# A change to a kernel

A Trainium2 kernel in raw Bass. Each change is traced through the code before it is run; then its result is given, and at the end why.

## The inputs

From the reference program:

~~~python
D_MODEL = 1024
BATCH = 1
SEQ = 256
DEPTH = 2
DEC_BATCH = 8
DEC_SEQ = 4
PAST_LEN = 256
PAGE_SIZE = 128
POOL_WIDTH = D_MODEL // 4
POOL_WINDOWS = (2, 4, 8, 16)
POOL_GROUPS = len(POOL_WINDOWS)
POOL_GROUP_WIDTH = POOL_WIDTH // POOL_GROUPS
POOL_BUF = max(POOL_WINDOWS) - 1
CONV_WIDTH = D_MODEL // 4
CONV_K = 31
CONV_BUF = CONV_K - 1
ATT_HEADS = 4
ATT_HEAD_DIM = D_MODEL // 8
ATT_WIDTH = ATT_HEADS * ATT_HEAD_DIM
ROT_DIM = ATT_HEAD_DIM // 4
ROPE_THETA = 500000.0
MOBA_BLOCK = 256
MOBA_TOPK = 3
MOBA_QUERY_ROWS = 128
MIX_WIDTH = POOL_WIDTH + CONV_WIDTH + ATT_WIDTH
IN_WIDTH = POOL_WIDTH + 2 * CONV_WIDTH + 3 * ATT_WIDTH
N_MEM = 256
MEM_HEADS = 4
MEM_HEAD_DIM = D_MODEL // MEM_HEADS
D_FF = ((8 * D_MODEL // 3 + 127) // 128) * 128
EPS = 1e-6
kernel_name = 'hybrid_pool_conv_moba_decoder_step'
~~~

The reference program's inputs, by name, type and shape:

~~~text
x_prompt: float32 [1, 256, 1024]
x_sample: float32 [8, 4, 1024]
cache_att_k: float32 [2, 20, 128, 4, 128]
cache_att_v: float32 [2, 20, 128, 4, 128]
cache_mem_k: float32 [2, 8, 256, 4, 256]
cache_mem_v: float32 [2, 8, 256, 4, 256]
state_pool: float32 [2, 8, 15, 256]
state_conv: float32 [2, 8, 30, 256]
page_table: int32 [8, 2]
mem_prompt: float32 [1, 256, 1024]
ln_ffn1: float32 [2, 1024]
w_ffn1_in: float32 [2, 1024, 5632]
w_ffn1_out: float32 [2, 2816, 1024]
ln_mix: float32 [2, 1024]
w_in: float32 [2, 1024, 2304]
pool_w: float32 [2, 4, 64, 64]
pool_scale: float32 [2, 256]
conv_dw_w: float32 [2, 31, 256]
conv_dw_b: float32 [2, 256]
conv_ln_g: float32 [2, 256]
conv_ln_b: float32 [2, 256]
conv_pw_w: float32 [2, 256, 256]
conv_pw_b: float32 [2, 256]
att_q_norm: float32 [2, 128]
att_k_norm: float32 [2, 128]
w_out: float32 [2, 1024, 1024]
ln_cross: float32 [2, 1024]
ln_mem: float32 [2, 1024]
w_cq: float32 [2, 1024, 1024]
w_ckv: float32 [2, 1024, 2048]
cq_norm: float32 [2, 256]
ck_norm: float32 [2, 256]
w_co: float32 [2, 1024, 1024]
ln_ffn2: float32 [2, 1024]
w_ffn2_in: float32 [2, 1024, 5632]
w_ffn2_out: float32 [2, 2816, 1024]
~~~

## The kernel

This version passes the check below. Parts that the changes do not touch are left out, as marked.

~~~python
from contextlib import ExitStack
import numpy as np
import concourse.bass as bass
from concourse import mybir
F32 = mybir.dt.float32
F32R = mybir.dt.float32r
I32 = mybir.dt.int32
ACT = mybir.ActivationFunctionType
ALU = mybir.AluOpType
AX = mybir.AxisListType
P = 128
D_MODEL, SEQ, DEPTH, SAMPLES, NEW, PAST, PAGE = 1024, 256, 2, 8, 4, 256, 128
TS = SAMPLES * NEW
T = SEQ + TS
KD = D_MODEL // P
D_FF = ((8 * D_MODEL // 3 + 127) // 128) * 128
KF = D_FF // P
POOL_W, CONV_W, HEADS, DH = 256, 256, 4, 128
ATT_W = HEADS * DH
WINDOWS = (2, 4, 8, 16)
PBUF, CONV_K = max(WINDOWS) - 1, 31
CBUF = CONV_K - 1
N_MEM, MDH = 256, 256
PAGES = PAST // PAGE
ROPE_DIM, THETA = DH // 4, 500000.0
# ... lines 26 to 30 left out
SHIFTS, LANES = 4, 32
TAP_GROUPS = (CONV_K + SHIFTS - 1) // SHIFTS
BLOCKS = CONV_W // LANES
XS = SEQ + SHIFTS * (TAP_GROUPS - 1)
COLS = {}
# ... lines 36 to 39 left out
N_CONST = _at
# ... lines 41 to 48 left out
EARLY_PARAMS = ("ln_ffn1", "ln_mix", "ln_cross", "ln_mem", "ln_ffn2")
# ... lines 50 to 61 stand in the diff
_u = _t = 0
for _name, _nu, _nt in (("f1in", KF, KF), ("f1out", 12, 4), ("win", 9, 0),
# ... lines 64 to 67 left out
        UNITS[_name] = _u
    TURNS.setdefault(_name, []).extend(range(_t, _t + _nt))
# ... lines 70 to 76 stand in the diff
FIRST = 0
WIN_USED = {2: 8, 4: 9}
WIN_TURN = {0: 0, 1: 1, 6: 2, 7: 3, 8: 4}
CKV_USED = 10
USED = 26
UNIT = 2048
OUT_PARTS = (8, 8, KF - 16)
def shape_constants():
# ... lines 85 to 96 left out
    inv, first = np.zeros((P, 2), np.float32), np.zeros((P, 2, max(WINDOWS)), np.float32)
    for g, win in enumerate(WINDOWS):
# ... lines 99 to 103 left out
    half = ROPE_DIM // 2
# ... lines 105 to 116 left out
def trunk_kernel(nc, a, o):
    with ExitStack() as ctx:
# ... lines 119 to 128 left out
        raw = sb("raw_weights", [2, UNIT])
        w_hi = sb("w_hi", [2, UNIT], F32R)
        w_lo = sb("w_lo", [2, UNIT], F32R)
        x = sb("x_residual", [KD, T])
        const = sb("shape_consts", [N_CONST])
# ... lines 134 to 145 left out
        pages = nc.alloc_sbuf_tensor_at("pages", [1, SAMPLES * PAGES], I32, offset=region(SAMPLES * PAGES))
# ... lines 147 to 159 left out
        y_hi = at("y_hi", [KD, T], F32R, y_at)
        y_lo = at("y_lo", [KD, T], F32R, y_at + 4 * KD * T)
# ... lines 162 to 169 left out
        norm_r = sb("norm_r", [T])
        kv_at = region(2 * 2048)
        mem_kv = at("mem_kv", [2, 2, D_MODEL], F32, kv_at)
        att_kv = at("att_kv", [2, PAGES, ATT_W], F32, kv_at)
        rows_in = at("rows_in", [2, 2, D_MODEL], F32, kv_at)
# ... lines 175 to 177 left out
        conv_acc = at("conv_acc", [2, T], F32, kv_at + 8192 + 16 * T)
# ... lines 179 to 193 left out
        g_hi = at("g_hi", [KF, T], F32R, arena)
        g_lo = at("g_lo", [KF, T], F32R, arena + 4 * KF * T)
# ... lines 196 to 203 left out
        v_t = az("v_t", [HEADS, T])
# ... lines 205 to 223 left out
        y_rows = at("y_rows", [3, D_MODEL], F32, y_at)
        assert cursor[0] <= nc.sbuf_usable_end, (cursor[0], nc.sbuf_usable_end)
        G = ctx.enter_context(nc.psum_tensor("pairs", [P, 2, 2, 512], F32))
        M = ctx.enter_context(nc.psum_tensor("fixed", [P, 4, 512], F32))
        SCORES, STAT, OUTS, NEWS, CX_OUTS = 0, 1, 2, 3, 1
        CONV_SUMS = (STAT, OUTS)
        def sem(name):
            return ctx.enter_context(nc.semaphore(name))
        raw_landed = [sem(f"raw_landed{i}") for i in range(2)]
        hi_ready, lo_ready, unit_used = sem("hi_ready"), sem("lo_ready"), sem("unit_used")
        acc_ready, acc_free = sem("acc_ready"), sem("acc_free")
        ident_landed, const_landed, rows_landed, pages_landed = (sem(n) for n in ("ident_landed", "const_landed", "rows_landed", "pages_landed"))
# ... lines 236 to 241 stand in the diff
        sq_ready, stat_ready, root_ready, h_ready = (sem(n) for n in ("sq_ready", "stat_ready", "root_ready", "h_ready"))
        gate_scaled, silu_ready, g_ready = sem("gate_scaled"), sem("silu_ready"), sem("g_ready")
        x_rounded, m_rounded = sem("x_rounded"), sem("m_rounded")
        gate_ready, zsq_ready, rq_ready, z_normed, z_done = (
            sem(n) for n in ("gate_ready", "zsq_ready", "rq_ready", "z_normed", "z_done"))
        mixer_idle, mixer_params, states_in = sem("mixer_idle"), sem("mixer_params"), sem("states_in")
# ... lines 248 to 263 left out
        conv_done, ln_sum, ln_centred, ln_sq, ln_var, ln_root, ln_out, conv_silu = (
            sem(n) for n in ("conv_done", "ln_sum", "ln_centred", "ln_sq", "ln_var", "ln_root", "ln_out", "conv_silu"))
        y_ready, m_ready, mk_sq, mk_root, mk_ready = (
            sem(n) for n in ("y_ready", "m_ready", "mk_sq", "mk_root", "mk_ready"))
        rows_ready, sample_rows_ready, final_landed = sem("rows_ready"), sem("sample_rows_ready"), sem("final_landed")
        final_turned = sem("final_turned")
# ... lines 270 to 278 left out
        def par(L, name, k=0):
            r = PROWS[name][0] + k
            return prm_all[:, L, r:r + 1]
# ... lines 282 to 301 left out
        def spread_q(dve, att):
            for d in range(1 if att else 2):
                src = (M[:, :, 0:TS].rearrange("p h (b t) -> p b h t", t=NEW) if att else
                       ap(z, d * T + SEQ, [[NEW, SAMPLES], [2 * T, HEADS], [1, NEW]]))
                last = dve.tensor_copy(diagonal(d), src)
# ... lines 307 to 313 left out
        def normalise_probs(dve, L, exp_sem, exp_value, tile, parts, done):
            dve.wait_ge(exp_sem, exp_value)
            dve.reciprocal(sm(48, 8), sm(24, 8))
            dve.drain()
# ... lines 318 to 338 stand in the diff
                    m, q = divmod(prev - UNITS[name], 3)
# ... lines 340 to 351 left out
        def by_quadrants(u):
            return 2 <= u % N_UNITS - UNITS["win"] <= 5
        def parts(u, half, n):
# ... lines 355 to 365 stand in the diff
                if UNITS[f] <= u < UNITS[f] + 12:
                    return OUT_PARTS[(u - UNITS[f]) % 3]
            return 8
# ... lines 369 to 376 stand in the diff
            return att_h[:, slot - 4] if slot >= 4 else (att_v2 if slot >= 2 else att_kv)[:, slot % 2]
# ... lines 378 to 432 left out
        def _(sp):
# ... lines 434 to 437 left out
            for half, (x_sem, w_sem) in enumerate(((x_first_landed, first_half_landed), (x_landed, raw_landed[0]))):
                s, k = slice(half * D_MODEL // 2, (half + 1) * D_MODEL // 2), slice(half * KD // 2, (half + 1) * KD // 2)
                sp.dma_start(rows_in[:, 0, :, s], x_rows[:, :, s]).then_inc(x_sem, 16)
                if half == 0:
                    sp.dma_start(x_sample_rows, a["x_sample"].rearrange("b t d -> (b t) d")).then_inc(x_sem, 16)
                for g in range(2):
                    sp.dma_start(first_raw[:, k, g, :], first_in[:, k, g, :]).then_inc(w_sem, 16)
# ... lines 445 to 469 stand in the diff
                    for n, nk in enumerate(OUT_PARTS):
                        load(L, 0, UNITS[name] + 3 * m + n, v[L, m, :, 8 * n:8 * n + nk, :], nk)
            def win(L):
                by_cols = a["w_in"].rearrange("l (k p) (m c) -> l m p k c", p=P, c=256)
                for n, (kind, m) in enumerate(WIN_UNITS):
                    if kind == "cols":
                        load(L, 0, UNITS["win"] + n, by_cols[L, m])
                    else:
                        c0 = 3 * 256 + (ATT_W if kind == "k" else 0)
                        rows = a["w_in"][L, 4 * m * P:4 * (m + 1) * P, c0:c0 + ATT_W].rearrange("(k p) c -> p k c", p=P)
                        load(L, 0, UNITS["win"] + n, rows, c=ATT_W)
# ... lines 481 to 483 left out
                    load(L, 0, UNITS[name] + n, v[L, m])
# ... lines 485 to 500 stand in the diff
                ffn_in(L, "f1in", a["w_ffn1_in"])
# ... lines 502 to 504 left out
                for n in range(2):
# ... lines 506 to 514 stand in the diff
                    rows, cols = slice(4 * (n % 2) * P, 4 * (n % 2 + 1) * P), slice(n // 2 * 512, (n // 2 + 1) * 512)
                    load(L, 0, UNITS["ckv"] + n, a["w_ckv"][L, rows, cols].rearrange("(k p) c -> p k c", p=P), c=512)
# ... lines 517 to 529 stand in the diff
            pool.memset(eps, EPS).then_inc(fills_done, 1)
            pool.memset(diag[:, :, :, :], 0.0).then_inc(fills_done, 1)
            pool.memset(pool_w[:, :, :], 0.0).then_inc(fills_done, 1)
            pool.wait_ge(pages_landed, 16)
            load_params(pool, LATE_PARAMS, rows_landed)
# ... lines 535 to 541 stand in the diff
                    return pool.tensor_tensor(out, a, b, ALU.add)
# ... lines 543 to 545 left out
                first = cc("inv_first").rearrange("p (c t) -> p c t", c=2)[:, c, :]
# ... lines 547 to 591 left out
                for name, tile in (("att_k", k_tok), ("att_v", v_tok)):
# ... lines 593 to 623 left out
        def _(act):
            def copy(out, in_):
# ... lines 626 to 632 stand in the diff
                else:
# ... lines 634 to 651 stand in the diff
                act.activation(norm_r[:, :], M[:, STAT, 0:T], ACT.Sqrt, bias=eps, scale=1.0 / D_MODEL).then_inc(root_ready, 1)
            def ffn(L, first, fin, fout):
# ... lines 654 to 665 left out
                after = (L, 1) if fout == "f1out" else (L + 1, 0)
# ... lines 667 to 674 left out
                if fout == "f1out":
                    split(L, 0, u0 + 12)
                elif L + 1 < DEPTH:
                    split(L + 1, 0, 0)
                if after[0] < DEPTH:
                    norm_in(*after, 3)
            def sample_rows(m):
                act.wait_ge(final_turned, m + 1)
                copy(y_rows[0:TS, 2, 2 * m * P:2 * (m + 1) * P], M[0:TS, 2 * (m % 2) + 1, 0:2 * P]).then_inc(sample_rows_ready, 1)
            def memory_squares():
                act.wait_ge(mem_landed, 16)
# ... lines 686 to 688 left out
                act.activation(sm(3, 2), sm(1, 2), ACT.Sqrt, bias=eps, scale=1.0 / D_MODEL).then_inc(mem_sq, 1)
# ... lines 690 to 706 stand in the diff
                    copy(out, G[:, t % 2, 0, :]).then_inc(kt_half, 1)
                def att_keys(b):
# ... lines 709 to 711 left out
                    act.wait_ge(acc_ready, passed(L, 0, t))
# ... lines 713 to 841 left out
                for j in range(2):
# ... lines 843 to 846 left out
                    act.wait_ge(acc_ready, passed(L, 0, t))
                    copy(y_hi[:, 4 * j:4 * j + 4, 0:SEQ].rearrange("p (e k) t -> p e k t", e=2),
                         G[:, t % 2, :, :].rearrange("p e (k t) -> p e k t", k=2)).then_inc(cx_hi, 1)
                for n in range(4):
                    split(L, 0, UNITS["co"] + n + 1)
                    if n > 0:
# ... lines 853 to 859 stand in the diff
                return dve.tensor_tensor(out, in0, in1, op)
            def stt(out, in0, scalar, in1, op0, op1):
                return dve.scalar_tensor_tensor(out, in0, scalar, in1, op0, op1)
            def split(L, i, u, halves=range(2)):
                n = chunks_of(u) * 128
# ... lines 865 to 872 stand in the diff
                    if k < n and items[k][0] is not None:
                        items[k][0]()
                    if 1 <= k <= n:
                        _, src, hi, lo = items[k - 1]
                        dve.tensor_copy(hi, src)
                    if k >= 2:
                        _, src, hi, lo = items[k - 2]
# ... lines 880 to 883 left out
            def norm_in(L, n, m):
                rows_lo(L, n, m)
                if m > 0:
                    squares_sum(L, n, m)
            def rows_lo(L, n, m):
                for k in (2 * m, 2 * m + 1):
                    dve.wait_ge(x_rounded, L * 32 + 8 * n + k + 1)
                    stt(h_lo[:, k, :], x[:, k, :], par(L, NORMS[n], k), h_hi[:, k, :].bitcast(F32), ALU.mult, ALU.subtract).then_inc(h_ready, 1)
# ... lines 892 to 902 left out
            def scaled(out, in_):
                return tt(out, in_, ap(norm_r, 0, [[0, 2], [1, T]]), ALU.mult)
            def free(ins):
                return ins.then_inc(acc_free, 1)
            def acc(L, t, i=0):
                dve.wait_ge(acc_ready, passed(L, i, t))
                return G[:, t % 2, :, :]
            def residual(L, t, m, scale):
                pair = acc(L, t)
                free(stt(x[:, 2 * m:2 * m + 2, :], pair[:, :, 0:T], scale, x[:, 2 * m:2 * m + 2, :], ALU.mult, ALU.add))
            def ffn(L, which, fin, fout):
# ... lines 914 to 934 left out
                after = (L, 1) if fout == "f1out" else (L + 1, 0)
                for m in range(4):
                    for n in range(3 * m + 1, 3 * m + 4):
# ... lines 938 to 941 left out
                        if m > 0 and n == 3 * m + 1:
                            if after[0] < DEPTH:
                                norm_in(*after, m - 1)
                            else:
                                final_rows(m - 1)
                        if L == 0 and fout == "f1out" and n == 2:
# ... lines 948 to 958 stand in the diff
                dve.drain()
                for c in range(2):
                    dve.tensor_scalar(rows_in[:, 1, c, :], rows_in[:, 1, c, :], sm(3 + c), None, ALU.mult).then_inc(mem_norm, 1)
# ... lines 962 to 965 left out
            def final_rows(m):
                dve.wait_ge(final_turned, m + 1)
                dve.tensor_copy(y_rows[:, 0:2, 2 * m * P:2 * (m + 1) * P], M[:, 2 * (m % 2), :].rearrange("p (c d) -> p c d", c=2)
                                ).then_inc(rows_ready, 1)
            dve.sem_inc(acc_free, 2)
# ... lines 971 to 976 stand in the diff
                    ins = dve.tensor_copy(x[:, :, SEQ:T], bank[:, 0:KD * TS].rearrange("p (k t) -> p k t", k=KD))
                elif n == 5:
# ... lines 979 to 982 left out
                if n == 4:
# ... lines 984 to 991 stand in the diff
                    for m in range(2, 4):
                        rows_lo(L, 0, m)
# ... lines 994 to 996 left out
                dve.wait_ge(const_landed, 16)
# ... lines 998 to 1011 left out
                free(dve.drain())
                dve.memset(tap_cols[P - LANES:P, (TAP_GROUPS - 1) * BLOCKS:], 0.0)
                def unit_lo(n):
                    split(L, 0, UNITS["win"] + n + 1)
                    if n == 0:
                        norm_root(L, 1)
# ... lines 1018 to 1025 stand in the diff
                dve.drain()
# ... lines 1027 to 1032 left out
                for c in range(2):
                    last = dve.tensor_copy(conv_new(c)[:, :, CBUF:], fresh[:, 2 + c, :].rearrange("p (b t) -> p b t", b=SAMPLES))
# ... lines 1035 to 1078 left out
                tt(rope_tmp[:, :, :], M[:, 0:2, 0:T], sin2, ALU.mult)
                dve.drain()
# ... lines 1081 to 1093 stand in the diff
                    out = ap(probs, 2 * j * 384, [[384, 2], [256, 2], [1, P]])
                    tt(out, blocks, causal4, ALU.add)
# ... lines 1096 to 1104 left out
                for c in range(2):
                    last = stt(conv_acc[:, c, :], M[:, STAT, 0:T], -1.0 / CONV_W, conv_acc[:, c, :], ALU.mult, ALU.add)
                last.then_inc(ln_centred, 1)
                def value_tokens(c):
                    n = P if c < 2 else TS
                    dve.tensor_copy(v_tok[0:n, c, :], acc(L, TURNS["tok"][c])[0:n, 1, :]).then_inc(toks_taken, 1)
                def tokens_free(c):
                    dve.wait_ge(keys_taken, L * 3 + c + 1)
                    free(dve.drain())
# ... lines 1114 to 1116 left out
                tt(sprobs[:, PAST:], M[:, NEWS, 0:TS], cc("own"), ALU.add)
                dve.drain()
# ... lines 1119 to 1129 stand in the diff
                dve.wait_ge(s_turned, L * 2 + 1)
                spread_p(dve)
                dve.tensor_copy(new_probs_t[0:TS, :], M[0:TS, SCORES, PAST:PAST + ROWS]).then_inc(s_probs_t, 1)
                value_tokens(2)
# ... lines 1134 to 1149 stand in the diff
                free(dve.tensor_copy(pstate[0:CBUF, 1, :], pair[0:CBUF, 1, 256:512]))
# ... lines 1151 to 1269 left out
                def prompt_rows(j):
                    pair = acc(L, TURNS["cx_o"][j]).rearrange("p e (k t) -> p e k t", k=2)
                    hi = y_hi[:, 4 * j:4 * j + 4, 0:SEQ].rearrange("p (e k) t -> p e k t", e=2)
                    lo = y_lo[:, 4 * j:4 * j + 4, 0:SEQ].rearrange("p (e k) t -> p e k t", e=2)
                    dve.wait_ge(cx_hi, L * 2 + j + 1)
                    free(tt(lo, pair, hi.bitcast(F32), ALU.subtract))
                    return dve.drain()
# ... lines 1277 to 1294 left out
        def _(pe):
            def mm(out, lhsT, rhs, start=True, stop=True, **kw):
                return pe.matmul(out, lhsT, rhs, start=start, stop=stop, **kw)
# ... lines 1298 to 1300 left out
            def unit(L, i, u, pair, rhs, first=True, last=True, nk=8, k0=0, tokens=T, wait=None):
                for k in range(nk):
                    if k % (nk // 2) == 0:
                        pe.wait_ge(lo_ready, half_value(L, i, u, k // (nk // 2)) + 4)
                    if wait is not None:
                        wait(k0 + k)
                    r_hi, r_lo = rhs(k0 + k)
# ... lines 1308 to 1316 stand in the diff
                for k in range(2):
                    ins = mm(M[:, STAT, 0:T], ones[:, :], x_squares[:, k, :], k == 0, k == 1)
# ... lines 1319 to 1323 left out
            def ffn(L, which, n, fin, fout):
                def pair_in(i):
                    for j in range(2):
                        pair = take(L, TURNS[fin][j], i)
                        unit(L, i, UNITS[fin] + j, pair, h, wait=h_wait(L, n))
# ... lines 1329 to 1332 left out
                    pair_in(i)
# ... lines 1334 to 1339 stand in the diff
                        if q == 0 and m > 0 and fout == "f2out" and L + 1 == DEPTH:
# ... lines 1341 to 1348 stand in the diff
                pe.wait_ge(mem_norm, 2)
# ... lines 1350 to 1354 left out
            def final_turn(L, m):
                pe.wait_ge(acc_free, passed(L, 0, TURNS["f2out"][m]))
                if m > 1:
                    pe.wait_ge(rows_ready, m - 1)
                    pe.wait_ge(sample_rows_ready, m - 1)
                for c in range(3):
                    n = P if c < 2 else TS
                    for e in range(2):
                        at_e = (c % 2) * 2 * P + e * P
                        ins = turn(M[0:n, 2 * (m % 2) + c // 2, at_e:at_e + P], x[:, 2 * m + e, c * P:c * P + n])
                ins.then_inc(final_turned, 1)
# ... lines 1366 to 1389 left out
            for L in range(DEPTH):
# ... lines 1391 to 1404 left out
                def win(n):
                    pair = take(L, TURNS["win"][WIN_TURN[n]])
                    unit(L, 0, UNITS["win"] + n, pair, h, wait=h_wait(L, 1))
                    if n == 0:
                        norm(L, 1)
                def four_chunks(n, banks, first):
                    u = UNITS["win"] + n
                    for k in range(4):
                        if k % 2 == 0:
                            pe.wait_ge(lo_ready, half_value(L, 0, u, k // 2) + 4)
                        r_hi, r_lo = h(k + (0 if first else 4))
# ... lines 1416 to 1424 stand in the diff
                    for hd in range(HEADS):
                        ins = mm(M[head_rows(hd), SCORES, 0:PAST], diag[:, 0, b * HEADS + hd, :], att_kt[:, b % 2, hd, :],
                                 b == 0, b == SAMPLES - 1, skip_group_check=True)
# ... lines 1428 to 1438 stand in the diff
                    att_turned(b + 2)
                win(0)
# ... lines 1441 to 1461 left out
                pe.wait_ge(z_normed, L + 1)
# ... lines 1463 to 1470 stand in the diff
                        for hd in range(HEADS):
# ... lines 1472 to 1504 left out
                att_scores(SAMPLES - 2)
# ... lines 1506 to 1513 stand in the diff
                        hd = 2 * j + e
                        turn(pair[:, e, 0:P], probs[:, hd, 0:P])
# ... lines 1516 to 1521 stand in the diff
                ins.then_inc(ln_var, 1)
# ... lines 1523 to 1603 left out
                def ckv(n):
# ... lines 1605 to 1607 left out
                    for k in range(4):
                        if k % 2 == 0:
                            pe.wait_ge(lo_ready, half_value(L, 0, u, k // 2) + 4)
                        s = slice(k * 512, (k + 1) * 512)
                        row, first, last = 4 * (n % 2) + k, n % 2 == 0 and k == 0, n % 2 == 1 and k == 3
# ... lines 1613 to 1621 stand in the diff
                    for half in range(2):
                        pair = take(L, TURNS["mem_k"][2 * b + half])
                        for q in range(4):
                            for c in range(2):
                                hd = 4 * half + q
                                col = 256 * (q % 2) + P * c
# ... lines 1628 to 1755 left out
    ins = {key[3:]: nc.dram_tensor(key, a.shape, _mybir.dt.from_np(a.dtype), kind="ExternalInput").ap() for key, a in arrays.items()}
# ... lines 1757 to 1760 left out
~~~

## The check

Each version is built for the chip and then run in the instruction-level simulator with its race detector on. The run must end, and the outputs must be finite and agree with the reference within bounds. A version can fail by a data race, a semaphore race, a deadlock, NaN or inf, wrong values, a read of memory that it has not written, or a refusal by the build. The simulator fills memory that was never written with NaN and refuses most reads of bytes that still belong to an earlier tile.

## Change 1, to the kernel above

~~~diff
--- before.py
+++ after.py
@@ -50,12 +50,12 @@
 LATE_PARAMS = tuple(_n for _n in PROWS if _n not in EARLY_PARAMS)
 N_EARLY = sum(PROWS[_n][1] for _n in EARLY_PARAMS)
 N_LATE = N_PROWS - N_EARLY
-START_ORDER = (5, 0, 1, 4, 2, 3)
+START_ORDER = (5, 0, 4, 1, 2, 3)
 CX_ORDER = []
 for _n in range(4):
     CX_ORDER += ["mem_k"] * 4
 CX_ORDER += ["mkt", "mkt", "cx_s", "cx_s", "cx_pt", "cx_pt", "cx_o", "cx_o"]
-MIX_ORDER = (["state_in"] + ["win"] * 2 + ["q", "k"] + ["win", "win", "att_k", "win", "att_k"] + ["att_s"] * 2 + ["att_k"] * 6
+MIX_ORDER = (["state_in"] + ["win"] * 2 + ["q", "k"] + ["win", "win", "att_k", "att_k", "win"] + ["att_s"] * 2 + ["att_k"] * 6
              + ["att_pt"] * 2 + ["tok"] * 3 + ["pool", "state_out"] + ["att_o"] * 2 + ["pw"])
 WIN_UNITS = (("cols", 1), ("cols", 2), ("q", 0), ("q", 1), ("k", 0), ("k", 1), ("cols", 0), ("cols", 7), ("cols", 8))
 UNITS, TURNS = {}, {}
@@ -70,7 +70,6 @@
     _u += _nu
     _t += _nt
 N_UNITS = _u
-RING_UNITS = N_UNITS + N_UNITS % 2
 N_TURNS = _t
 assert N_TURNS % 2 == 0
 QUADS = ATT_W // 128
@@ -236,6 +235,7 @@
         mem_turned, mem_taken = sem("mem_turned"), sem("mem_taken")
         act_rows_landed = sem("act_rows_landed")
         mem_landed, x_landed = sem("mem_landed"), sem("x_landed")
+        last_summed, last_added = sem("last_summed"), sem("last_added")
         x_first_landed, first_half_landed = sem("x_first_landed"), sem("first_half_landed")
         fills_done, start_turned, start_taken = sem("fills_done"), sem("start_turned"), sem("start_taken")
         mem_sq, mem_norm = sem("mem_squared"), sem("mem_normed_s")
@@ -318,21 +318,23 @@
             for h in range(HEADS):
                 for c, s in enumerate(parts):
                     dve.tensor_scalar(tile[:, h, s], tile[:, h, s], sm(48 + 2 * h + c), None, ALU.mult).then_inc(done, 1)
+        def slot(L, u):
+            return (u + L * N_UNITS) % 2
         def raw_value(L, i, u):
-            per_layer = RING_UNITS // 2 - (u % 2) * (RING_UNITS - N_UNITS)
-            return 32 * (L * per_layer + i + u // 2 + 1)
+            past = sum((N_UNITS + 1 - slot(l, slot(L, u))) // 2 for l in range(L))
+            return 32 * (past + i + u // 2 + 1)
         def half_value(L, i, u, half):
-            return L * (2 * RING_UNITS) + i * 4 + (2 * u + half + 1)
-        def half_inc(u, half):
-            return 1 + (2 * (RING_UNITS - N_UNITS) if (u == N_UNITS - 1 and half) else 0)
+            return L * (2 * N_UNITS) + i * 4 + (2 * u + half + 1)
         def turn_value(L, i, t):
             return L * N_TURNS + i * 2 + (t + 1)
         def passed(L, i, t):
             return turn_value(L, i, t) + 2
         def release(u):
             prev = u - 2
-            if prev < 0:
+            if prev == -1:
                 return "turn", -1
+            if prev < -1:
+                return "unit", CKV_USED + 8 + 7 - USED
             for name in UNITS:
                 nu = {"f1out": 12, "f2out": 12}.get(name)
                 if nu and UNITS[name] <= prev < UNITS[name] + nu:
@@ -355,11 +357,11 @@
             if not by_quadrants(u):
                 return [slice(half * n, half * n + n)]
             return [slice(half * n + k * ATT_W, half * n + (k + 1) * ATT_W) for k in range(2)]
-        def loaded(tile, u, s):
-            cols = tile[:, u % 2, s]
+        def loaded(tile, L, u, s):
+            cols = tile[:, slot(L, u), s]
             return cols.rearrange("p (h j r) -> p h j r", h=HEADS, j=QUADS) if by_quadrants(u) else cols
-        def laid_out(tile, u, s):
-            cols = tile[:, u % 2, s]
+        def laid_out(tile, L, u, s):
+            cols = tile[:, slot(L, u), s]
             return cols.rearrange("p (j h r) -> p h j r", h=HEADS, j=QUADS) if by_quadrants(u) else cols
         def chunks_of(u):
             for f in ("f1out", "f2out"):
@@ -369,8 +371,14 @@
         def kv_slot(n):
             return n % 2 + (2 if n >= SAMPLES and n % 4 >= 2 else 0)
         def page_slot(n):
-            if n >= SAMPLES + 4:
+            if n in (6, 7):
+                return n
+            if SAMPLES <= n < SAMPLES + 2:
+                return 6 + n - SAMPLES
+            if SAMPLES + 4 <= n < SAMPLES + 6:
                 return n - SAMPLES
+            if SAMPLES + 6 <= n:
+                return n % 2
             return kv_slot(n)
         def page_tile(n):
             slot = page_slot(n)
@@ -445,25 +453,25 @@
             def load(L, i, u, src, nk=8, gates=False, c=256):
                 sp.wait_ge(lo_ready, half_value(L, i, u, 1))
                 sp.sem_inc(sp_passed, 1)
-                dst = raw[:, u % 2, 0:nk * 256]
+                dst = raw[:, slot(L, u), 0:nk * 256]
                 if gates:
                     dst = dst.rearrange("p (k g c) -> p k g c", g=2, c=P)
                     for g in range(2):
-                        sp.dma_start(dst[:, :, g, :], src[:, :, g, :]).then_inc(raw_landed[u % 2], 16)
+                        sp.dma_start(dst[:, :, g, :], src[:, :, g, :]).then_inc(raw_landed[slot(L, u)], 16)
                 else:
-                    sp.dma_start(dst.rearrange("p (k c) -> p k c", c=c), src).then_inc(raw_landed[u % 2], 32)
+                    sp.dma_start(dst.rearrange("p (k c) -> p k c", c=c), src).then_inc(raw_landed[slot(L, u)], 32)
             def ffn_in(L, name, w):
                 v = w.rearrange("l (k p) (g m c) -> l m p k g c", p=P, g=2, c=P)
                 for j in range(2):
                     if L > 0 or UNITS[name] + j > 0:
                         load(L, FIRST, UNITS[name] + j, v[L, j], gates=True)
-                if L == 0 and name == "f1in":
-                    sp.dma_start(const[:, P:], a["shape_constants"][:, P:]).then_inc(const_landed, 16)
-                    sp.dma_start(rows_in[:, 1, :, :], a["mem_prompt"].rearrange("o (c p) d -> p (o c) d", p=P)).then_inc(mem_landed, 16)
-                    sp.dma_start(pages[:, :], a["page_table"].rearrange("(o b) c -> o (b c)", o=1)).then_inc(pages_landed, 16)
                 with sp.Fori(1, KF // 2) as i:
                     for j in range(2):
                         load(L, i, UNITS[name] + j, v[L, i * 2 + j], gates=True)
+                if L == 0 and name == "f1in":
+                    sp.dma_start(rows_in[:, 1, :, :], a["mem_prompt"].rearrange("o (c p) d -> p (o c) d", p=P)).then_inc(mem_landed, 16)
+                    sp.dma_start(const[:, P:], a["shape_constants"][:, P:]).then_inc(const_landed, 16)
+                    sp.dma_start(pages[:, :], a["page_table"].rearrange("(o b) c -> o (b c)", o=1)).then_inc(pages_landed, 16)
             def ffn_out(L, name, w):
                 v = w.rearrange("l (k p) (m c) -> l m p k c", p=P, c=256)
                 for m in range(4):
@@ -485,16 +493,16 @@
             def cached_pages(L, order):
                 of = None
                 for n in order:
-                    b = n - SAMPLES
                     if n % SAMPLES != of:
                         of = n % SAMPLES
                         numbers = page_numbers(sp, of)
-                    if b < 2:
-                        sp.wait_ge(acc_ready, passed(L, 0, TURNS["att_k"][n - 2]))
-                    elif b < 4:
+                    if n in (6, 7, SAMPLES + 4, SAMPLES + 5):
+                        sp.wait_ge(acc_ready, passed(L, 0, TURNS["win"][WIN_TURN[8]]))
+                    elif n in (SAMPLES + 2, SAMPLES + 3):
                         sp.wait_ge(score_done, L * (2 * SAMPLES) + SAMPLES)
                     else:
-                        sp.wait_ge(acc_ready, passed(L, 0, TURNS["win"][WIN_TURN[8]]))
+                        last = {SAMPLES: 6, SAMPLES + 1: 7, SAMPLES + 6: 4, SAMPLES + 7: 5}.get(n, n - 2)
+                        sp.wait_ge(acc_ready, passed(L, 0, TURNS["att_k"][last]))
                     sp.sem_inc(sp_passed, 1)
                     load_pages(sp, L, n, numbers)
             for L in range(DEPTH):
@@ -506,9 +514,9 @@
                     load(L, 0, UNITS["wout"] + n, by_cols[L, n])
                 if L == 0:
                     sp.wait_ge(pages_landed, 16)
-                cached_pages(L, (2,))
+                cached_pages(L, (2, 3))
                 load(L, 0, UNITS["wout"] + 2, by_cols[L, 2])
-                cached_pages(L, (3, 4, 12, 5, 13, 6, 14, 7, 15, 8, 9, 10, 11))
+                cached_pages(L, (6, 7, 4, 12, 5, 13, 14, 15, 8, 9, 10, 11))
                 load(L, 0, UNITS["wout"] + 3, by_cols[L, 3])
                 square(L, "cq", a["w_cq"], range(4))
                 for n in range(8):
@@ -517,13 +525,18 @@
                 square(L, "co", a["w_co"], range(4))
                 ffn_in(L, "f2in", a["w_ffn2_in"])
                 ffn_out(L, "f2out", a["w_ffn2_out"])
-            for m in range(4):
+            def prompt_rows(s):
+                sp.dma_start(o["y_prompt"].rearrange("o (c p) d -> p (o c) d", p=P)[:, :, s], y_rows[:, 0:2, s]).then_inc(final_landed, 16)
+            for m in range(3):
                 s = slice(2 * m * P, 2 * (m + 1) * P)
                 sp.wait_ge(rows_ready, m + 1)
-                sp.dma_start(o["y_prompt"].rearrange("o (c p) d -> p (o c) d", p=P)[:, :, s], y_rows[:, 0:2, s]).then_inc(final_landed, 16)
+                prompt_rows(s)
                 sp.wait_ge(sample_rows_ready, m + 1)
                 sp.dma_start(o["y_sample"].rearrange("b t d -> (b t) d")[:, s], y_rows[0:TS, 2, s]).then_inc(final_landed, 16)
-            sp.wait_ge(final_landed, 128)
+            for e in range(2):
+                sp.wait_ge(rows_ready, 4 + e)
+                prompt_rows(slice((6 + e) * P, (7 + e) * P))
+            sp.wait_ge(final_landed, 144)
         @block.gpsimd
         def _(pool):
             pool.memset(ones[:, :], 1.0).then_inc(fills_done, 1)
@@ -535,7 +548,7 @@
             pool.dma_start(o["s_pool"][:, :, 0:PBUF - NEW, :], a["state_pool"][:, :, NEW:PBUF, :]).then_inc(carry_landed, 16)
             pool.dma_start(o["s_conv"][:, :, 0:CBUF - NEW, :], a["state_conv"][:, :, NEW:CBUF, :]).then_inc(carry_landed, 16)
             pool.wait_ge(fills_done, 4)
-            pool.wait_ge(start_taken, 6)
+            pool.wait_ge(start_taken, 4)
             pool.wait_ge(const_landed, 16)
             def pooling(c):
                 def add(out, a, b):
@@ -626,7 +639,7 @@
                 return act.activation(out, in_, ACT.Copy)
             def split(L, i, u, base=0):
                 n = chunks_of(u) * 128
-                act.wait_ge(raw_landed[u % 2], raw_value(L, i, u))
+                act.wait_ge(raw_landed[slot(L, u)], raw_value(L, i, u))
                 kind, n_before = release(u)
                 if kind == "turn":
                     act.wait_ge(acc_ready, passed(L, i, n_before))
@@ -634,18 +647,20 @@
                     act.wait_ge(unit_used, L * USED + n_before + 1)
                 for half in range(2):
                     for s in parts(u, half, n):
-                        last = copy(laid_out(w_hi, u, s), loaded(raw, u, s))
-                    last.then_inc(hi_ready, half_inc(u, half))
+                        last = copy(laid_out(w_hi, L, u, s), loaded(raw, L, u, s))
+                    last.then_inc(hi_ready, 1)
             NORMS = ("ln_ffn1", "ln_mix", "ln_cross", "ln_ffn2")
             def norm_in(L, n, m):
-                if n == 0 and L == 0:
-                    act.wait_ge(start_taken, (4, 4, 5, 6)[m])
-                elif n == 0:
+                if n == 0:
                     act.wait_ge(acc_free, passed(L - 1, 0, TURNS["f2out"][m]))
                 else:
                     act.wait_ge(acc_free, passed(L, 0, TURNS[("", "f1out", "wout", "co")[n]][m]))
+                rows_hi(L, n, m)
+                rows_squared(m)
+            def rows_hi(L, n, m):
                 for k in (2 * m, 2 * m + 1):
                     act.activation(h_hi[:, k, :], x[:, k, :], ACT.Copy, scale=par(L, NORMS[n], k)).then_inc(x_rounded, 1)
+            def rows_squared(m):
                 act.activation(x_squares[:, 2 * m:2 * m + 2, :], x[:, 2 * m:2 * m + 2, :], ACT.Square).then_inc(sq_ready, 1)
             def norm_root(L, n):
                 act.wait_ge(stat_ready, L * 4 + n + 1)
@@ -690,17 +705,29 @@
             load_params(act, EARLY_PARAMS, act_rows_landed)
             act.wait_ge(fills_done, 4)
             copy(sm(95), eps)
+            def first_weights(half, landed, value):
+                act.wait_ge(landed, value)
+                s = slice(half * UNIT // 2, (half + 1) * UNIT // 2)
+                copy(w_hi[:, 0, s], raw[:, 0, s]).then_inc(hi_ready, 1)
+            def first_rows(n):
+                at_n = START_ORDER.index(n)
+                act.wait_ge(start_turned, at_n + 1)
+                copy(x[:, 2 * n:2 * n + 2, 0:SEQ], M[:, at_n % 4, :].rearrange("p (k t) -> p k t", k=2))
+                act.drain()
             for L in range(DEPTH):
                 if L == 0:
+                    first_weights(0, first_half_landed, 32)
+                    act.wait_ge(start_taken, 3)
+                    rows_hi(L, 0, 0)
+                    first_rows(1)
+                    rows_hi(L, 0, 1)
+                    first_weights(1, raw_landed[0], raw_value(L, 0, 0))
+                    first_rows(2)
+                    rows_hi(L, 0, 2)
+                    act.wait_ge(start_taken, 4)
+                    rows_hi(L, 0, 3)
                     for m in range(4):
-                        if m % 2 == 0:
-                            if m == 0:
-                                act.wait_ge(first_half_landed, 32)
-                            else:
-                                act.wait_ge(raw_landed[0], raw_value(L, 0, 0))
-                            s = slice(m * UNIT // 4, (m + 2) * UNIT // 4)
-                            copy(w_hi[:, 0, s], raw[:, 0, s]).then_inc(hi_ready, half_inc(0, m // 2))
-                        norm_in(L, 0, m)
+                        rows_squared(m)
                 ffn(L, 0, "f1in", "f1out")
                 def key_half(L, t, n, out):
                     act.wait_ge(acc_ready, passed(L, 0, t))
@@ -853,7 +880,11 @@
                         norm_in(L, 3, n - 1)
                 norm_in(L, 3, 3)
                 ffn(L, 1, "f2in", "f2out")
-            sample_rows(3)
+            s = slice(6 * P, 8 * P)
+            act.wait_ge(final_turned, 5)
+            copy(y_rows[0:TS, 2, s], M[0:TS, 1, 0:2 * P]).then_inc(sample_rows_ready, 1)
+            act.wait_ge(sample_rows_ready, 4)
+            act.dma_start(o["y_sample"].rearrange("b t d -> (b t) d")[:, s], y_rows[0:TS, 2, s]).then_inc(final_landed, 16)
         @block.vector
         def _(dve):
             def tt(out, in0, in1, op):
@@ -865,8 +896,8 @@
                 for half in halves:
                     dve.wait_ge(hi_ready, half_value(L, i, u, half))
                     for s in parts(u, half, n):
-                        last = tt(laid_out(w_lo, u, s), loaded(raw, u, s), laid_out(w_hi, u, s).bitcast(F32), ALU.subtract)
-                    last.then_inc(lo_ready, half_inc(u, half))
+                        last = tt(laid_out(w_lo, L, u, s), loaded(raw, L, u, s), laid_out(w_hi, L, u, s).bitcast(F32), ALU.subtract)
+                    last.then_inc(lo_ready, 1)
             def hi_lo(items, done, first_step=None):
                 n = len(items)
                 for k in range(n + 2):
@@ -948,11 +979,24 @@
                             memory_scaled()
                         if L == 0 and fout == "f1out" and n == 5:
                             memory_taken()
-                    residual(L, TURNS[fout][m], m, 0.5)
+                    if m < 3 or after[0] < DEPTH:
+                        residual(L, TURNS[fout][m], m, 0.5)
                 if after[0] < DEPTH:
                     norm_in(*after, 3)
                 else:
-                    final_rows(3)
+                    last_rows(L)
+            def last_rows(L):
+                pair = G[:, TURNS["f2out"][3] % 2, :, :]
+                for e in range(2):
+                    if e == 0:
+                        dve.wait_ge(last_summed, 1)
+                    else:
+                        dve.wait_ge(acc_ready, passed(L, 0, TURNS["f2out"][3]))
+                    stt(x[:, 6 + e, :], pair[:, e, 0:T], 0.5, x[:, 6 + e, :], ALU.mult, ALU.add).then_inc(last_added, 1)
+                for e in range(2):
+                    dve.wait_ge(final_turned, 4 + e)
+                    s = slice((6 + e) * P, (7 + e) * P)
+                    dve.tensor_copy(y_rows[:, 0:2, s], M[:, 2 + e, 0:2 * P].rearrange("p (c d) -> p c d", c=2)).then_inc(rows_ready, 1)
             def memory_scaled():
                 dve.wait_ge(mem_sq, 1)
                 dve.reciprocal(sm(3, 2), sm(3, 2))
@@ -971,6 +1015,8 @@
             dve.sem_inc(lo_ready, 4)
             dve.sem_inc(mixer_idle, 1)
             for at_n, n in enumerate(START_ORDER):
+                if n in (1, 2):
+                    continue
                 dve.wait_ge(start_turned, at_n + 1)
                 bank = M[:, at_n % 4, :]
                 if n == 4:
@@ -984,8 +1030,8 @@
                     dve.drain()
                     split(0, 0, 0, (0,))
                     rows_lo(0, 0, 0)
-                    rows_lo(0, 0, 1)
             dve.drain()
+            rows_lo(0, 0, 1)
             for L in range(DEPTH):
                 if L == 0:
                     split(L, 0, 0, (1,))
@@ -1018,8 +1064,6 @@
                     dve.drain()
                 def win(n):
                     unit_lo(n)
-                    if n == 8:
-                        dve.wait_ge(acc_free, passed(L, 0, TURNS["att_k"][0]))
                     return acc(L, TURNS["win"][WIN_TURN[n]])
                 free(scaled(conv_a[:, :, :], win(0)[:, :, 0:T]))
                 free(scaled(conv_gate[:, :, :], win(1)[:, :, 0:T]))
@@ -1081,13 +1125,14 @@
                 tt(turned, turned, cos2, ALU.mult)
                 dve.drain()
                 tt(turned, turned, rope_tmp[:, :, :], ALU.add).then_inc(z_done, 1)
-                free(scaled(v_t[:, 2:4, :], win(8)[:, :, 0:T]))
+                split(L, 0, UNITS["wout"], (0,))
+                dve.wait_ge(acc_free, passed(L, 0, TURNS["att_k"][1]))
+                free(scaled(v_t[:, 2:4, :], acc(L, TURNS["win"][WIN_TURN[8]])[:, :, 0:T]))
+                split(L, 0, UNITS["wout"], (1,))
                 dve.wait_ge(sample_turned, L + 1)
                 spread_q(dve, att=True)
                 dve.tensor_copy(sample_qk[:, :, :, :], M[:, :, 0:2 * TS].rearrange("p h (g t) -> p h g t", g=2)).then_inc(q_diag_ready, 1)
                 for j in range(2):
-                    if j == 0:
-                        dve.wait_ge(acc_free, passed(L, 0, TURNS["att_k"][1]))
                     pair = acc(L, TURNS["att_s"][j])
                     blocks = pair.rearrange("p e (n c) -> p e n c", n=2)[:, :, :, 0:P]
                     causal4 = ap(const, COLS["causal"][0], [[0, 2], [0, 2], [1, P]])
@@ -1119,11 +1164,11 @@
                 dve.tensor_reduce(sm(64), sprobs[:, :], AX.X, ALU.max, negate=True)
                 dve.drain()
                 dve.tensor_scalar(sm(5), sm(64), DH ** -0.5, None, ALU.mult).then_inc(s_bias, 1)
-                value_tokens(0)
                 dve.wait_ge(s_exp, L * 2 + 1)
                 dve.reciprocal(sm(7), sm(6))
                 dve.drain()
                 dve.tensor_scalar(sprobs[:, :], sprobs[:, :], sm(7), None, ALU.mult).then_inc(s_probs, 1)
+                value_tokens(0)
                 tokens_free(0)
                 value_tokens(1)
                 tokens_free(1)
@@ -1134,16 +1179,15 @@
                 tokens_free(2)
                 dve.wait_ge(ln_root, L + 1)
                 dve.reciprocal(norm_r[:, :], norm_r[:, :])
-                dve.drain()
-                for c in range(2):
-                    last = stt(conv_acc[:, c, :], conv_acc[:, c, :], par(L, "conv_ln_g", c), norm_r[:, :], ALU.mult, ALU.mult)
-                last.then_inc(ln_out, 1)
                 pair = acc(L, TURNS["pool"][0])
                 dve.wait_ge(y_rounded, L * 4 + 2)
                 for c in range(2):
                     last = stt(y_lo[:, c, :], pair[:, c, 0:T], par(L, "pool_scale", c), y_hi[:, c, :].bitcast(F32), ALU.mult, ALU.subtract
                                ).then_inc(y_ready, 1)
                 free(dve.drain())
+                for c in range(2):
+                    last = stt(conv_acc[:, c, :], conv_acc[:, c, :], par(L, "conv_ln_g", c), norm_r[:, :], ALU.mult, ALU.mult)
+                last.then_inc(ln_out, 1)
                 pair = acc(L, TURNS["state_out"][0])
                 dve.tensor_copy(sstate[0:TS, :], pair[0:TS, 0, :])
                 dve.tensor_copy(pstate[0:PBUF, 0, :], pair[0:PBUF, 1, 0:256])
@@ -1308,9 +1352,9 @@
                     for m in range(2):
                         s = slice((2 * k + m) * P, (2 * k + m + 1) * P)
                         out = pair[:, m, 0:tokens]
-                        mm(out, w_hi[:, u % 2, s], r_hi, first and k == 0, False)
-                        mm(out, w_hi[:, u % 2, s], r_lo, False, False)
-                        ins = mm(out, w_lo[:, u % 2, s], r_hi, False, last and k == nk - 1)
+                        mm(out, w_hi[:, slot(L, u), s], r_hi, first and k == 0, False)
+                        mm(out, w_hi[:, slot(L, u), s], r_lo, False, False)
+                        ins = mm(out, w_lo[:, slot(L, u), s], r_hi, False, last and k == nk - 1)
                 return ins.then_inc(acc_ready if last else unit_used, 1)
             def norm(L, n):
                 pe.wait_ge(sq_summed, L * 4 + n + 1)
@@ -1334,6 +1378,9 @@
                 for m in range(4):
                     pair = take(L, TURNS[fout][m])
                     for q, nk in enumerate(OUT_PARTS):
+                        if q == 2 and m == 3 and fout == "f2out" and L + 1 == DEPTH:
+                            last_unit(L, pair, nk, 8 * q)
+                            continue
                         unit(L, 0, UNITS[fout] + 3 * m + q, pair, lambda k: (g_hi[:, k, :], g_lo[:, k, :]),
                                    q == 0, q == 2, nk, 8 * q,
                                    wait=(lambda k: pe.wait_ge(g_ready, L * (2 * KF) + which * KF + k + 1)) if m == 0 else None)
@@ -1341,8 +1388,29 @@
                             final_turn(L, m - 1)
                         if q == 0 and m == 1 and fout == "f1out" and L == 0:
                             memory_turn()
-                if fout == "f2out" and L + 1 == DEPTH:
-                    final_turn(L, 3)
+            def last_unit(L, pair, nk, k0):
+                u = UNITS["f2out"] + 11
+                for m in range(2):
+                    for k in range(nk):
+                        if m == 0 and k % (nk // 2) == 0:
+                            pe.wait_ge(lo_ready, half_value(L, 0, u, k // (nk // 2)) + 4)
+                        s = slice((2 * k + m) * P, (2 * k + m + 1) * P)
+                        out = pair[:, m, 0:T]
+                        mm(out, w_hi[:, slot(L, u), s], g_hi[:, k0 + k, :], False, False)
+                        mm(out, w_hi[:, slot(L, u), s], g_lo[:, k0 + k, :], False, False)
+                        ins = mm(out, w_lo[:, slot(L, u), s], g_hi[:, k0 + k, :], False, k == nk - 1)
+                    if m == 0:
+                        ins.then_inc(last_summed, 1)
+                ins.then_inc(acc_ready, 1)
+                for e in range(2):
+                    pe.wait_ge(last_added, e + 1)
+                    if e == 0:
+                        pe.wait_ge(rows_ready, 2)
+                        pe.wait_ge(sample_rows_ready, 3)
+                    turn(M[0:TS, 1, e * P:(e + 1) * P], x[:, 6 + e, SEQ:T], P)
+                    for c in range(2):
+                        ins = turn(M[:, 2 + e, c * P:(c + 1) * P], x[:, 6 + e, c * P:(c + 1) * P])
+                    ins.then_inc(final_turned, 1)
             def turn(out, in_, n=P):
                 return pe.transpose(out, in_, ident[0:n, 0:n])
             def memory_turn():
@@ -1416,9 +1484,9 @@
                         for j in range(QUADS):
                             out = banks[j]
                             s = slice((QUADS * k + j) * P, (QUADS * k + j + 1) * P)
-                            mm(out, w_hi[:, u % 2, s], r_hi, first and k == 0, False)
-                            mm(out, w_hi[:, u % 2, s], r_lo, False, False)
-                            ins = mm(out, w_lo[:, u % 2, s], r_hi, False, not first and k == 3)
+                            mm(out, w_hi[:, slot(L, u), s], r_hi, first and k == 0, False)
+                            mm(out, w_hi[:, slot(L, u), s], r_lo, False, False)
+                            ins = mm(out, w_lo[:, slot(L, u), s], r_hi, False, not first and k == 3)
                     ins.then_inc(unit_used if first else acc_ready, 1)
                 def att_scores(b):
                     pe.wait_ge(kt_whole, L * SAMPLES + b + 1)
@@ -1428,11 +1496,12 @@
                     ins.then_inc(score_done, 1)
                 def att_turned(b):
                     pair = take(L, TURNS["att_k"][b])
+                    tile = page_tile(b)
                     pe.wait_ge(kv_sem(False, b), kv_value(L, False, b))
                     for hd in range(HEADS):
                         for c in range(PAGES):
                             col = 256 * (hd % 2) + P * c
-                            ins = turn(pair[:, hd // 2, col:col + P], att_kv[:, b % 2, c, hd * P:(hd + 1) * P])
+                            ins = turn(pair[:, hd // 2, col:col + P], tile[:, c, hd * P:(hd + 1) * P])
                     ins.then_inc(acc_ready, 1)
                 def att_keys(b):
                     att_scores(b)
@@ -1463,8 +1532,8 @@
                 for g in range(2):
                     ins = mm(M[:, g, 0:T], cc("swap"), z[:, QUADS * g, :])
                 ins.then_inc(rope_turned, 1)
+                att_turned(1)
                 win(8)
-                att_turned(1)
                 pe.wait_ge(z_done, L * 2 + 1)
                 for g in range(2):
                     for j in range(QUADS):
@@ -1506,8 +1575,7 @@
                 for hd in range(HEADS):
                     ins = mm(M[head_rows(hd), NEWS, 0:TS], sample_qk[:, hd, 0, :], sample_qk[:, hd, 1, :])
                 ins.then_inc(news_done, 1)
-                att_scores(SAMPLES - 1)
-                for j in range(2):
+                def probs_turned(j):
                     pair = take(L, TURNS["att_pt"][j])
                     pe.wait_ge(p_probs, L * 16 + 4 * j + 4)
                     for e in range(2):
@@ -1516,6 +1584,9 @@
                         turn(pair[:, e, P:2 * P], probs[:, hd, P:2 * P])
                         ins = turn(pair[:, e, 2 * P:3 * P], probs[:, hd, 2 * P:3 * P])
                     ins.then_inc(acc_ready, 1)
+                probs_turned(0)
+                att_scores(SAMPLES - 1)
+                probs_turned(1)
                 pe.wait_ge(ln_sq, L + 1)
                 for c in range(2):
                     ins = mm(M[:, STAT, 0:T], ones[:, :], conv_sq[:, c, :], c == 0, c == 1)
@@ -1613,9 +1684,9 @@
                         for c in range(2):
                             tok = slice(c * P, (c + 1) * P)
                             out = M[:, 2 + c, :]
-                            mm(out, y_hi[:, row, tok], w_hi[:, u % 2, s], first, False)
-                            mm(out, y_hi[:, row, tok], w_lo[:, u % 2, s], False, False)
-                            ins = mm(out, y_lo[:, row, tok], w_hi[:, u % 2, s], False, last)
+                            mm(out, y_hi[:, row, tok], w_hi[:, slot(L, u), s], first, False)
+                            mm(out, y_hi[:, row, tok], w_lo[:, slot(L, u), s], False, False)
+                            ins = mm(out, y_lo[:, row, tok], w_hi[:, slot(L, u), s], False, last)
                     ins.then_inc(unit_used, 1)
                 def mem_keys(b):
                     pe.wait_ge(kv_sem(True, b), kv_value(L, True, b))
~~~

### Trace

1. Hunks in order.
- `START_ORDER` and `MIX_ORDER` swap neighbours; `RING_UNITS` goes; `last_summed` and `last_added` arrive.
- `slot(L, u)` replaces `u % 2` for raw, w_hi and w_lo. `raw_value`, `half_value`, `release` and the increments change.
- `page_slot` and the waits and order of `cached_pages` change.
- SP: mem_prompt, the rest of const and the page table load after the f1in loop. The tail now counts 144.
- GpSimd waits `start_taken` 4.
- ACT: it takes start rows 1 and 2, squares later, and stores the last sample rows.
- DVE: start loop skips 1 and 2; `last_rows`; win(8), `value_tokens(0)` and `ln_out` move.
- PE: `last_unit`, att_turned(1) before win(8), `probs_turned(0)` before the last `att_scores`.

2. Ring arithmetic. KF is 22. Units are f1in 22, f1out 12, win 9, wout 4, cq 4, ckv 8, co 4, f2in 22, f2out 12, which gives 97, provided the cut table lists no others. Layer 0 has 49 even and 48 odd units. For L=1, u=0: slot 1, `past` = (98-1)//2 = 48, value 32*49, the 49th load on that semaphore. For u=1: slot 0, past = 49, value 32*50. For u=2: slot 1, 32*50. All match the load order. `half_value` counts two per unit with no padding and every increment is 1. SP's wait of 2u+2 against the seeded 4 means that unit g-2 is split, in the same slot. The counts agree.

3. `release`. For u=1 of layer 1, the earlier holder is f2out unit 11, freed by the last turn: `"turn", -1`. For u=0 it is f2out unit 10, whose use is count 10+8+7 = 25. The wait is 26 + (-1) + 1 = 26, and USED is 26: right. Question: is `release(0)` ever asked with a loop index i above 0? Then `unit_used >= L*26` would not move with i, and w_hi could be overwritten while PE reads it. The printed splits run one unit ahead: `split(L + 1, 0, 0)` and `UNITS["co"] + n + 1`. A loop written as fin+1 and fin+2 would get turn -1+2i and turn 0+2i, both right. The ACT f1in loop is left out, so this stays unsettled.

4. Start rows. Order 5,0,4,1,2,3 gives banks 0,1,2,3,0,1. DVE takes 5,0,4,3: four increments, matching the waits of 3 and 4. Row 2 reuses bank 0 after 5 is taken and row 3 bank 1 after 0 is taken, both DVE takes, counts 1 and 2; PE's wait lines are left out. ACT waits `start_taken` 3, so x[:,0:2] and the sample columns exist for `rows_hi(0)`. `first_rows(1)` waits start_turned 4, reads bank 3, writes x[:,2:4,0:SEQ], then `act.drain()` precedes `rows_hi`. `first_rows(2)` waits 5 and reads bank 0. DVE's `rows_lo` waits x_rounded, which ACT raises after writing those rows. DVE half 0 needs hi_ready 1, given before ACT waits on DVE's third take; half 1 needs 2, given after `rows_hi(0, 0, 1)`, and DVE calls it after the start loop. No cycle.

5. Moved loads. mem_prompt, const and pages now follow all f1in loads, which need ACT and DVE to advance. DVE's `const_landed` wait at layer start comes after the printed start code; the memory work on DVE and PE is placed in f1out (n == 2, m == 1). GpSimd waits pages_landed before its late parameters, and nothing printed in f1in needs those. The caller of `memory_squares` is left out; a call inside f1in would hang, but its consumers sit in f1out.

6. att_k[1] before win(8). The turn order becomes win6, win7, att_k0, att_k1, win8, att_s0. PE calls `att_turned(1)` then `win(8)`: it agrees. `acc_free` is a shared count, so frees must be in turn order. DVE now waits `passed(L, 0, TURNS["att_k"][1])` before freeing win8, and att_s0 follows DVE's own free, so the dropped wait is not missed. DVE's halves of wout 0 equal the old `unit_lo(8)` split. PE's win(8) needs only att_k0's free, so DVE waiting on att_k1 does not stop PE. ACT's freeing lines are cut.

7. Pages. Keys 0 to 5 sit in slots n%2; keys 6 and 7 in 6 and 7 after win(8), the last reader of h. Values: 8 and 9 in slots 6 and 7 after att_k[6] and [7] are turned; 10 and 11 in 2 and 3 after scores; 12 and 13 in 4 and 5 after win(8); 14 and 15 in 0 and 1 after att_k[4] and [5]. Every reuse waits on the turn that reads the previous tenant, and `att_turned` uses `page_tile(b)`. SP order 2,3,wout2,6,7,4,12,5,13,14,15,8.. never waits for a turn whose page is later in the list. The bodies of `kv_sem` and `kv_value` are left out; whether they follow page_slot cannot be seen.

8. `probs_turned(0)` before `att_scores(7)`. att_pt0 needs att_k6 freed and p_probs 4. Different banks from SCORES, so no group is disturbed. DVE must give p_probs before it waits for the last score; its place is cut, with the prompt's causal add printed well before the sample softmax.

9. `value_tokens(0)` after s_probs: s_exp follows s_bias on ACT, and no printed wait makes s_exp need toks_taken. `ln_out`: the reciprocal of norm_r is followed by `free(dve.drain())` before `conv_acc` reads norm_r, so the removed drain is replaced. Could ACT wait ln_out before rounding the pool rows (y_rounded L*4+2)? That would be a cycle; ACT's lines are cut.

10. `last_unit`. nk = 6; start is False, and q=0 opened both banks of the pair. The m=0 sum ends, `last_summed` rises on the matmul itself, and PE goes on in the other bank while DVE reads the first. The Trainium skill's PSUM page makes a collision a matter of one bank and quadrant, and each [pair, e] is its own 2 KiB bank. DVE adds x[:,6], raises last_added 1; PE then waits rows_ready 2 and sample_rows_ready 3, so banks 2, 3 and 1 are drained. Samples go to bank 1, prompt rows to 2+e. While PE fills banks 1 and 3 for e=1, DVE reads only bank 2; ACT reads bank 1 after final_turned 5. DVE read bank 0 earlier.

11. Tail counts. final_turned 3+2 = 5; rows_ready 3+2 = 5; sample_rows_ready 3+1 = 4, awaited by ACT before its own DMA. final_landed: SP 3*2+2 = 8 and ACT 1, 9*16 = 144. The skipped last `acc_free` had only final_turn(3) as a printed waiter, now gone.

12. Weighing. No printed line gives a fault. The riskiest new access is DVE reading half of the last pair while PE writes on, closed by `last_summed` on the finished bank and separate banks. Left open are ACT's f1in loop against `release(0)`, kv counting, and ACT's order around ln_out. The forecast is a pass, with a race or hang in cut lines as the remaining risk.

Verdict before the run: it passes the check (chance of passing: 72 in 100).

### Result

The version passed the check. It also gave the right result on a Trainium2 chip.

## Why change 1 passed

A near version failed with a data race:

~~~text
PsumBankConflict: PSUM bank conflict (core 0): PE WRITE(fixed) and the earlier DVE READ(fixed) both use PSUM bank 6, partitions 0-31, and nothing orders them: the earlier instruction is DVE instruction #1247 and engine PE is only synchronized with DVE instructions through #1246.
Prior Instruction I-4910 : DVE TensorCopy wait:S[final_turned]>=4 out=[dt.float32@y_rows_127_set+768:[[3072, 128], [1024, 2], [1, 128]]] in=[dt.float32@fixed_set+1024:[[2048, 128], [256, 2], [1, 128]]]  update:S[rows_ready]++1
[cut]
~~~

From that version to this one:

~~~diff
--- before.py
+++ after.py
@@ -694,10 +694,4 @@
                 if after[0] < DEPTH:
                     norm_in(*after, 3)
-                else:
-                    s = slice(6 * P, 8 * P)
-                    act.wait_ge(final_turned, 5)
-                    copy(y_rows[0:TS, 2, s], M[0:TS, 3, 0:2 * P]).then_inc(sample_rows_ready, 1)
-                    act.wait_ge(sample_rows_ready, 4)
-                    act.dma_start(o["y_sample"].rearrange("b t d -> (b t) d")[:, s], y_rows[0:TS, 2, s]).then_inc(final_landed, 16)
             def sample_rows(m):
                 act.wait_ge(final_turned, m + 1)
@@ -887,5 +881,9 @@
                 norm_in(L, 3, 3)
                 ffn(L, 1, "f2in", "f2out")
-            sample_rows(3)
+            s = slice(6 * P, 8 * P)
+            act.wait_ge(final_turned, 5)
+            copy(y_rows[0:TS, 2, s], M[0:TS, 1, 0:2 * P]).then_inc(sample_rows_ready, 1)
+            act.wait_ge(sample_rows_ready, 4)
+            act.dma_start(o["y_sample"].rearrange("b t d -> (b t) d")[:, s], y_rows[0:TS, 2, s]).then_inc(final_landed, 16)
         @block.vector
         def _(dve):
@@ -999,6 +997,5 @@
                     dve.wait_ge(final_turned, 4 + e)
                     s = slice((6 + e) * P, (7 + e) * P)
-                    at_e = M[:, 2, :].rearrange("p (c e d) -> p c e d", c=2, e=2)[:, :, e, :]
-                    dve.tensor_copy(y_rows[:, 0:2, s], at_e).then_inc(rows_ready, 1)
+                    dve.tensor_copy(y_rows[:, 0:2, s], M[:, 2 + e, 0:2 * P].rearrange("p (c d) -> p c d", c=2)).then_inc(rows_ready, 1)
             def memory_scaled():
                 dve.wait_ge(mem_sq, 1)
@@ -1410,9 +1407,8 @@
                     if e == 0:
                         pe.wait_ge(rows_ready, 2)
-                        pe.wait_ge(sample_rows_ready, 2)
-                    for c in range(3):
-                        n = P if c < 2 else TS
-                        at_e = (c % 2) * 2 * P + e * P
-                        ins = turn(M[0:n, 2 + c // 2, at_e:at_e + P], x[:, 6 + e, c * P:c * P + n])
+                        pe.wait_ge(sample_rows_ready, 3)
+                    turn(M[0:TS, 1, e * P:(e + 1) * P], x[:, 6 + e, SEQ:T], P)
+                    for c in range(2):
+                        ins = turn(M[:, 2 + e, c * P:(c + 1) * P], x[:, 6 + e, c * P:(c + 1) * P])
                     ins.then_inc(final_turned, 1)
             def turn(out, in_, n=P):
~~~

The riskiest place is the tail, where PE transposes the last two column blocks while DVE drains them. On DVE both `last_added` increments come before either copy to `y_rows`. So PE's `pe.wait_ge(last_added, e + 1)` at e = 1 does not wait for the e = 0 copy.

The near version put both blocks into `M[:, 2 + c // 2, ...]`, so e = 1 wrote the bank that DVE was reading. Its message fits: the DVE copy waits `final_turned` 4, reads `fixed` at element 1024 (two 512-element banks in, `M[:, 2]`) and writes `y_rows` at 768, which is 6 * 128, hence e = 0. PE is synchronized only through #1246 and the copy is #1247. The PE instruction is cut, but the DVE copy runs only once `final_turned` is 4, and after that PE has only the e = 1 transposes left to issue, so it is one of them.

Here `M[:, 2 + e, ...]` gives each block its own bank. Bank 3 is then needed for e = 1, so samples go to bank 1. Its earlier reader is `sample_rows(2)`, so `pe.wait_ge(sample_rows_ready, 3)` is required, and `pe.wait_ge(rows_ready, 2)` covers bank 2. ACT reads bank 1 only after `final_turned` 5.

The message names the bank, the partitions 0-31 and the missing order; that unordered accesses of two engines to one bank and quadrant conflict even at different columns is in the Trainium skill's PSUM page.

The trace in hindsight. Step 10 decided it: "While PE fills banks 1 and 3 for e=1, DVE reads only bank 2", with the waits 2 and 3. Step 12 ranks the split `G` pair as riskier; the near run failed in `M`.

Step 7 is false in "Every reuse waits on the turn that reads the previous tenant": pages 10 and 11 wait on `score_done`, as that step itself says.

Step 5 rested on left-out lines: a DVE `const_landed` wait before f1in would hang, since SP now loads const after that loop, so the pass puts it after. The pass also settles, for the simulator, the doubts on `release(0)`, `kv_value`, the place of p_probs and ACT's order around `ln_out`. The slot and tail counts (97 units, 144) recount correctly.

To carry over. When a drain is split so that one half is read while the other is written, check that the halves lie in different PSUM banks, and recount the ready values for the earlier readers of every bank newly used.
